# A change to a kernel

A Trainium2 kernel in raw Bass. Each change is traced through the code before it is run; then its result is given, and at the end why.

## The inputs

From the reference program:

~~~python
D_MODEL = 1024
BATCH = 1
SEQ = 256
DEPTH = 1
HEAD_DIM = 64
A_HEADS = 4
B_HEADS = 4
C_HEADS = 8
C_KV_HEADS = 2
A_W = A_HEADS * HEAD_DIM
B_W = B_HEADS * HEAD_DIM
C_QW = C_HEADS * HEAD_DIM
C_KVW = C_KV_HEADS * HEAD_DIM
N_BRANCH = 3
IN_SIZES = (A_W, A_W, A_W, B_W, B_W, B_W, B_HEADS, C_QW, C_KVW, C_KVW, D_MODEL, D_MODEL, D_MODEL)
IN_COLS = sum(IN_SIZES)
MOBA_BLOCK = 256
MOBA_TOPK = 3
Q_BLOCK = 128
WINDOW = 128
NUM_BUCKETS = 32
MAX_DISTANCE = 4096
D_FF = 2816
CONV_WIDTH = 3
EPS = 1e-6
NEG = -1e30
SCALE = HEAD_DIM ** -0.5
MEM_LEN = 256
D_MIX = D_MODEL
D_RWKV = D_MIX // 2
D_CONV = D_MIX - D_RWKV
RWKV_HEAD = 64
RWKV_HEADS = D_RWKV // RWKV_HEAD
CONV_WIDTH_2 = 31
DECAY_LORA = 64
AAA_LORA = 64
MV_LORA = 32
GATE_LORA = 128
XA_HEADS = 4
XA_HEAD_DIM = D_MODEL // XA_HEADS
D_FF_2 = -(-8 * D_MODEL // (3 * 256)) * 256
RMS_EPS = 1e-6
LN_EPS = 1e-5
GN_EPS = 64e-5
DECAY_SCALE = math.exp(-0.5)
N_RWKV_COLS = 3 * D_RWKV + DECAY_LORA + AAA_LORA + GATE_LORA
def setup_inputs(seed=0):
    out = dict(first_inputs(seed))
    for name, value in second_inputs(seed + 1).items():
        if name != "x":
            out[name + "_2"] = value
    return out
def setup_inputs(seed=0):
    import zlib
    import numpy as np
    out = dict(_drawn_inputs(seed))
    spreads = {}
    factors = {'sinks': 3.041, 'conv_b': 2.691, 'conv_ln_b_2': 4.463, 'k_k_2': 7.708, 'lnx_b_2': 5.841}
    for name, (base, spread) in spreads.items():
        noise = np.random.default_rng([zlib.crc32(name.encode()), seed]).standard_normal(out[name].shape)
        drawn = base * np.exp(spread * noise) if base else spread * noise
        out[name] = __import__('jax').numpy.asarray(drawn.astype(out[name].dtype))
    for name, factor in factors.items():
        out[name] = (out[name] * factor).astype(out[name].dtype)
    return out
~~~

## The kernel

This version passes the check below. Parts that the changes do not touch are left out, as marked.

~~~python
import math
from contextlib import ExitStack
import numpy as np
import concourse.bass as bass
from concourse import mybir
F32 = mybir.dt.float32
F32R = mybir.dt.float32r
ALU = mybir.AluOpType
ACT = mybir.ActivationFunctionType
AX = mybir.AxisListType
P = 128
T = 256
# ... lines 13 to 24 left out
CHUNK = 64
# ... lines 26 to 90 left out
LATE_PARTS = (("ident32", 32), ("heads", 32), ("center", P), ("spread", 4 * P))
# ... lines 92 to 117 left out
SEMAPHORES = (
# ... lines 119 to 130 left out
    "lora_in", "lora_ready", "lora_out", "logw_ready", "cum2_ready", "decay_ready", "kk_ready",
# ... lines 132 to 143 left out
        self.engine, self.semaphore, self.count, self.turn, self.per_turn = engine, semaphore, 0, None, 0
# ... lines 145 to 152 left out
def build(nc, x_in, mem_in, weights, fb_w, pairs_vec, vec_in, rows_in, masks_in, late_in, onehot_in, table_in,
          row_small, lora_in, bias_scratch, out):
    with ExitStack() as ctx:
        def sb(name, shape, dt=F32, where=ctx):
            return where.enter_context(nc.sbuf_tensor(name, shape, dt))
        sems = {name: ctx.enter_context(nc.semaphore(name)) for name in SEMAPHORES}
        raw_in = [ctx.enter_context(nc.semaphore(f"raw_in_{s}")) for s in range(RAW)]
        out_freed = [sems["out_freed_0"], sems["out_freed_1"]]
        ps = ctx.enter_context(nc.psum_tensor("ps", [P, 8, 512], F32))
# ... lines 162 to 182 left out
        def m(name):
            at, width = MASKS[name]
            return masks[:, at:at + width]
# ... lines 186 to 224 left out
        wa = xn[:, 1, 0:2 * T].rearrange("p (a n) -> p a n", a=2)
        rs = xn[:, 1, 2 * T:3 * T]
        mg = xn[:, :, :].rearrange("p a n -> p (a n)").rearrange("p (k n) -> p k n", k=KD)
        def mixed_tiles(i):
            if i == IN2["lora"]:
                return (wa[:, 0, :], 12), (wa[:, 1, :], 13)
# ... lines 231 to 234 left out
        lora_w = row_gain[:, :].rearrange("p (a n) -> p a n", a=2)
# ... lines 236 to 246 left out
        def chunk_rows(c):
            return slice(64 * (c % 2), 64 * (c % 2) + 64)
# ... lines 249 to 261 left out
        def banks(b, count):
            return ps[:, b:b + count, :].rearrange("p a n -> p (a n)")
# ... lines 264 to 289 left out
        def _(pool):
# ... lines 291 to 325 left out
            pool.dma_start(lora_w[:, :, :], lora_in).then_inc(sems["lora_in"], 16)
            pool.wait_ge(sems["lora_out"], 3)
# ... lines 328 to 331 left out
        def _(act):
# ... lines 333 to 506 left out
            def mix_base(u, tiles):
                src = unit(u)
                for c, (dst, mu) in enumerate(tiles):
# ... lines 510 to 520 left out
            def lora_sigmoid(j, name, vec_name):
                act.wait_ge(sems["lora_out"], j + 1)
                for t in range(4):
                    A(rt(name, t), banks(2 + 2 * j, 2)[:, t * T:(t + 1) * T], ACT.Sigmoid,
                      bias=vec[:, VEC[vec_name] + t:VEC[vec_name] + t + 1]).then_inc(sems["logw_ready"], 1)
            n0, u0 = FIRST_SLAB["in2"], FIRST_UNIT["in2"]
            for i in range(11):
# ... lines 528 to 533 left out
                if i == 1:
                    wait_unit(u0)
                    A(wa[:, 1, :], wa[:, 1, :], ACT.Sigmoid).then_inc(sems["lora_ready"], 1)
                    A(wa[0:64, 0, :], wa[0:64, 0, :], ACT.Tanh).then_inc(sems["lora_ready"], 1)
                elif i == 3:
                    lora_sigmoid(0, "w", "w0")
                    lora_sigmoid(1, "a", "a0")
                    act.wait_ge(sems["lora_out"], 3)
                    A(rwide("g"), banks(6, 2), ACT.Copy).then_inc(sems["logw_ready"], 1)
# ... lines 543 to 545 left out
                elif i == 6:
# ... lines 547 to 550 left out
                    A(rwide("P"), rwide("P"), ACT.Exp, scale=-DECAY_SCALE).then_inc(sems["decay_ready"], 1)
                    act.wait_ge(sems["kkmax_ready"], 1)
                    A(rs[:, :], rs[:, :], ACT.Sqrt).then_inc(sems["kkrs_ready"], 1)
# ... lines 554 to 557 left out
            def to_token_rows(n, i, b):
                act.wait_ge(sems["tok_ready"], n)
                A(tok[:, i, :, :].rearrange("p a n -> p (a n)"), banks(b, 2), ACT.Copy).then_inc(sems["tok_evac"], 1)
# ... lines 561 to 568 left out
            def memory_until(point):
                while memory_items[0] < MEM_DONE[point]:
                    j = memory_items[0] - 1
                    if j == 2:
                        u = FIRST_UNIT["mem_b"] + 2
                        evacuated(u, A(wa[:, 0, :], unit(u)[:, 0:T], ACT.Sqrt, scale=1.0 / 512, bias=m("ln_eps")))
# ... lines 575 to 581 left out
            A(rwide("Pinv"), banks(6, 2), ACT.Copy).then_inc(sems["mv_evac"], 1)
            for c in range(CHUNKS):
                memory_until(f"r{c}")
                if c > 0:
                    act.wait_ge(sems["y2_mm"], c)
                    for e in range(2):
                        er = slice(64 * e, 64 * e + 64)
# ... lines 589 to 609 left out
            A(rs[:, :], bank(FIRST_UNIT["mem_c"] % 2)[:, 0:T], ACT.Sqrt, scale=1.0 / HD, bias=m("gn_eps"))\
# ... lines 611 to 620 left out
            sumsq("y1", lambda t: banks(4 + 2 * t, 2), acc_tile("out2"))
# ... lines 622 to 668 left out
            sumsq("y3", lambda t: banks(4 + 2 * t, 2), acc_tile("wo2"))
# ... lines 670 to 693 left out
            sumsq("y5", lambda t: banks(4 + 2 * t, 2), acc_tile("down2"))
        @block.vector
        def _(dve):
# ... lines 697 to 824 left out
            for qt, cols in enumerate((slice(0, P), slice(P, 384))):
# ... lines 826 to 886 left out
            def add_acc(name):
                for t in range(TT):
# ... lines 889 to 892 left out
                    V.tensor_tensor(x[:, t, :], x[:, t, :], banks(4 + 2 * t, 2), ALU.add).then_inc(sems["x_ready"], 1)
# ... lines 894 to 973 left out
            def mix_shifted(i):
# ... lines 975 to 977 left out
                for c, (dst, mu) in enumerate(mixed_tiles(i)):
# ... lines 979 to 984 left out
            for i in range(11):
# ... lines 986 to 1004 left out
                        do(V.tensor_tensor_scan(out=rt("P", t), data0=m("scan"), data1=rt("w", t), initial=0.0,
                                                op0=ALU.mult, op1=ALU.add))
# ... lines 1007 to 1017 left out
                elif i == 6:
                    dve.wait_ge(sems["kksum_ready"], 1)
                    V.tensor_scalar(rs[:, :], ps[:, 3, 0:T], 1e-24, None, ALU.max).then_inc(sems["kkmax_ready"], 1)
                elif i == 7:
                    dve.wait_ge(sems["kkrs_ready"], 1)
                    V.reciprocal(rs[:, :], rs[:, :]).then_inc(sems["kkinv_ready"], 1)
# ... lines 1024 to 1026 left out
                    do(V.tensor_copy(pc[:, :, :], r4("P")[:, :, CHUNK - 1:T:CHUNK]))
                elif i == 8:
                    dve.wait_ge(sems["kkb_ready"], 2)
                    do(V.tensor_tensor(rwide("kk"), rwide("kk"), banks(2, 2), ALU.mult))
# ... lines 1031 to 1050 left out
            def masked(i):
                dst, mask = products[i]
                dve.wait_ge(sems["prod1_ready"], i + 1)
                V.tensor_tensor(dst, banks(4 if i else 2, 2).rearrange("p (u n) -> p u n", u=16),
# ... lines 1055 to 1057 left out
            def first_inverse(dst, q, got, mask, signal):
                us = slice(8 * q, 8 * q + 8)
# ... lines 1060 to 1073 left out
            for level in range(1, LEVELS):
                for q in range(2):
                    us = slice(8 * q, 8 * q + 8)
# ... lines 1077 to 1083 left out
                if level == LEVELS - 1:
                    dve.wait_ge(sems["bonus_ready"], 1)
                    V.tensor_tensor(rwide("v"), banks(4, 2), rwide("v"), ALU.mult).then_inc(sems["bonus_evac"], 1)
                    splits(n_b + 2)
                for q in range(2):
                    us = slice(8 * q, 8 * q + 8)
# ... lines 1090 to 1094 left out
                for q in range(2):
                    us = slice(8 * q, 8 * q + 8)
# ... lines 1097 to 1106 left out
            for c in range(CHUNKS):
                rows, mt = chunk_rows(c), c // 2
# ... lines 1109 to 1123 left out
                V.tensor_scalar(u_side[rows, :, :, :].rearrange("p e t n -> p e (t n)"), ps[rows, 4:6, T:2 * T], -1.0, None,
# ... lines 1125 to 1146 left out
                elif c == 1:
                    u = FIRST_UNIT["mem_b"] + 2
                    wait_unit(u)
                    do(V.reciprocal(wa[:, 0, :], wa[:, 0, :]))
                    settle()
                    V.tensor_tensor(cacc[:, :, :], cacc[:, :, :], wa[:, 0, :].unsqueeze(1).broadcast_to([P, 4, T]),
# ... lines 1153 to 1156 left out
            V.tensor_tensor(rwide("w"), rwide("w"), banks(6, 2), ALU.add).then_inc(sems["ysum_ready"], 1)
# ... lines 1158 to 1162 left out
            for half in range(2):
                span = slice(half * 512, half * 512 + 512)
# ... lines 1165 to 1167 left out
            V.reciprocal(rs[:, :], rs[:, :]).then_inc(sems["ginv_ready"], 1)
            splits(n_o + 1)
            for half in range(2):
                span = slice(half * 512, half * 512 + 512)
# ... lines 1172 to 1182 left out
            def add_normed(name, acc, gain):
                dve.wait_ge(sems["row_gain_in"], 16 * (gain + 1))
                for t in range(TT):
                    do(V.scalar_tensor_tensor(out=xn[:, t, :], in0=banks(4 + 2 * t, 2), scalar=inverse_rms(name, t),
# ... lines 1187 to 1254 left out
        def _(pe):
            mm = nc.tensor.matmul
# ... lines 1257 to 1266 left out
            def three(dst, left, right, first, last):
                mm(dst, left[0], right[0], start=first, stop=False)
                mm(dst, left[0], right[1], start=False, stop=False)
                return mm(dst, left[1], right[0], start=False, stop=last)
            def features(n, u, fill, turn=0, tiles=2, between=None):
                bank_free(u, turn)
                hi, lo = slab(n, turn)
                for c in range(tiles):
                    if c and between:
                        between()
                    for k in range(KD):
                        if fill is not None and c == 0:
                            operand(fill, k)
                        w = slice(k * T + c * P, k * T + (c + 1) * P)
# ... lines 1281 to 1296 left out
            def token_products(name, left, ready, then=None):
                n0, count = FIRST_SLAB[name], dict(STAGE_SLABS)[name]
                for i in range(count):
                    hi, lo = slab(n0 + i)
                    ready(i)
                    for t in range(TT):
                        for kk in range(2):
                            k = 2 * i + kk
                            a = [part[:, k, t * P:(t + 1) * P] for part in left]
                            for half in range(2):
                                w = slice(kk * D + half * 512, kk * D + half * 512 + 512)
# ... lines 1308 to 1315 left out
            def token_narrow(n, u, first, width, between=None):
                hi, lo = slab(n)
                at = 0 if width == T else T
                for t in range(TT):
                    if t and between:
                        between()
                    for k in range(KD):
                        w = slice(k * T + first, k * T + first + width)
# ... lines 1324 to 1330 left out
            mm(ps[0:4, 6, 0:BIAS_ROW], table[:, 0:4], onehot[:, 0, :], start=True, stop=True)
            mm(ps[0:8, 7, 0:BIAS_ROW], table[:, 4:12], onehot[:, 1, :], start=True, stop=True)\
# ... lines 1333 to 1343 left out
            def forget_gates():
                pe.wait_ge(sems["fb_split"], 1)
                pe.wait_ge(sems["bias_row_ready"], 2)
                for k in range(KD):
                    w = slice(4 * k, 4 * k + 4)
# ... lines 1349 to 1351 left out
            def forget_sums():
                pe.wait_ge(sems["cum_row_ready"], 1)
                pe.wait_ge(sems["scores_freed"], 2)
                for t in range(TT):
                    last = mm(ps[:, 2, 4 * t:4 * t + 4], forget[:, 3, t * P:(t + 1) * P], ident[0:4, 0:4], start=True,
                              stop=True)
                last.then_inc(sems["cum_ready"], 1)
            def scores(g, after):
# ... lines 1360 to 1362 left out
                for pair in range(2):
                    qtile, ktile = {"A": (pair, 2 + pair), "B": (4 + pair, 6 + pair), "C": (8 + 2 * (g - 2) + pair, 12)}[kind]
                    for qt, cols in enumerate((slice(0, P), slice(P, 384))):
                        for i in range(2):
                            rows = slice(64 * i, 64 * i + 64)
                            last = mm(ps[:, 2 + 2 * pair + i, cols], qkT[rows, qtile, qt * P:(qt + 1) * P],
                                      qkT[rows, ktile, 0:(qt + 1) * P], start=True, stop=True)
# ... lines 1370 to 1378 left out
            def weighted_values(o):
# ... lines 1380 to 1383 left out
                for t, cols in enumerate((slice(0, T), slice(T, 384))):
                    for i in range(2):
                        col = {"A": 128 * pair + 64 * i, "B": 256 + 128 * pair + 64 * i, "C": 512 + 64 * i}[HEAD_GROUPS[g][0]]
                        last = mm(ps[64 * i:64 * i + 64, 6 + o % 2, t * P:T], v_tok[:, t, col:col + 64],
# ... lines 1388 to 1409 left out
            qkv_slab(6)
            qkv_slab(7)
            qkv_slab(8, transposed(1))
            values(1)
            scores(2, u0 + 7)
            def gate_slab(i, between=None):
                n, u = gate_place(i)
                used(features(n, u, None, between=between))
            def project(branch):
                stage, depth = "proj_" + "abc"[branch], (2, 2, 4)[branch]
                n, u, width = FIRST_SLAB[stage], FIRST_UNIT[stage], (D, D, 512)[branch]
                for q in range(4):
                    if q == 0 or branch == 2 and q == 2:
                        hi, lo = slab(n + q // 2)
                    bank_free(u + q)
                    at = q % 2 if branch == 2 else q
                    for c in range(2):
                        for k in range(depth):
                            w = slice(k * width + (2 * at + c) * P, k * width + (2 * at + c + 1) * P)
                            last = three(ps[:, (u + q) % 2, c * T:(c + 1) * T], (hi[:, w], lo[:, w]),
                                         (oT_hi[:, 2 * branch + k, :], oT_lo[:, 2 * branch + k, :]), k == 0, k == depth - 1)
                    used(last) if UNIT_SIGNAL[u + q][0] == "slab_used" else unit_done(last)
            for i in range(3):
                gate_slab(i)
            gate_slab(3, transposed(2))
            values(2)
            scores(3, u0)
            pe.wait_ge(sems["oT_lo_ready"], 2)
            project(0)
            for i in range(4, 7):
                gate_slab(i)
            gate_slab(7, transposed(3))
            values(3)
            pe.wait_ge(sems["oT_lo_ready"], 4)
            project(1)
            for i in range(8, 12):
                gate_slab(i)
            pe.wait_ge(sems["oT_lo_ready"], 8)
            project(2)
            hT = (hT_hi, hT_lo)
            token_products("w_o", hT, lambda i: operand(FILL["merged"], 2 * i + 1))
            transposes("ln2")
            def feed_loop(name, fill):
                n0, u0 = FIRST_SLAB[name], FIRST_UNIT[name]
                for j in range(2):
                    used(features(n0 + j, u0 + j, fill if j == 0 else None))
                with pe.Fori(0, (PAIRS - 1) // 2) as turn:
                    for j in range(2, 6):
                        used(features(n0 + j, u0 + j, None, turn))
            gT = (gT_hi, gT_lo)
            feed_loop("up", FILL["ln2"])
            def down_ready(i):
                if i == 5:
                    for u in (FIRST_UNIT["mem_a"] - 2, FIRST_UNIT["mem_a"] - 1):
                        pe.wait_ge(out_freed[u % 2], u // 2 + 1)
                    transposes("mem")
                pe.wait_ge(sems["g_lo_ready"], i + 1)
            def memory_slab(i):
                n, u = mem_place(i)
                bank_free(u)
                hi, lo = slab(n)
                for c in range(2):
                    for k in range(KD):
                        part = slice(c * P, (c + 1) * P)
                        if i < 4:
                            w = slice(k * T + c * P, k * T + (c + 1) * P)
                            left, right = (hi[:, w], lo[:, w]), (hTm_hi[:, k, :], hTm_lo[:, k, :])
                        else:
                            w = slice(k * T, (k + 1) * T)
                            left, right = (hTm_hi[:, k, part], hTm_lo[:, k, part]), (hi[:, w], lo[:, w])
                        last = three(ps[:, u % 2, c * T:(c + 1) * T], left, right, k == 0, k == KD - 1)
                        if c == 1 and k == KD - 1:
                            used(last)
                        yield
            token_products("down", gT, down_ready)
            operand(FILL["mem"], KD - 1)
            for i in range(MEM_A):
                for _ in memory_slab(i):
                    pass
            transposes("g0")
# ... lines 1490 to 1507 stand in the diff
            def to_tokens(b, name):
                for mt in range(TT):
                    for t in range(4):
                        last = nc.tensor.transpose(ps[:, b + mt, t * P:(t + 1) * P], rt(name, t)[:, mt * P:(mt + 1) * P],
                                                   ident)
                last.then_inc(sems["tok_ready"], 1)
            def convolve():
                pe.wait_ge(sems["taps_ready"], PE_TILES)
                u = FIRST_UNIT["in2"] + IN2["value"][0]
                pe.wait_ge(out_freed[u % 2], u // 2 + 1)
                for t in range(PE_TILES):
                    for r in range(TAPS_PER_GROUP):
                        for i in range(4):
                            for j in range(TAP_GROUPS):
                                tap = TAPS_PER_GROUP * j + r
                                if tap == TAPS:
                                    continue
                                rows = slice(32 * i, 32 * i + 32)
                                last = mm(ps[32 * j:32 * j + 32, 4 + i, t * T:t * T + T], tap_diag[t][rows, tap, :],
                                          glu[rows, t, tap:tap + T], start=(r == 0),
                                          stop=(r == TAPS_PER_GROUP - 1 or tap == TAPS - 1))
                last.then_inc(sems["conv_mm"], 1)
            def conv_totals():
                pe.wait_ge(sems["conv_evac"], 4)
                for i in range(4):
                    last = mm(ps[32 * i:32 * i + 32, 4, :], m("ident32"), partial[:, i, :], start=True, stop=True)
                last.then_inc(sems["conv_sum"], 1)
            n0, u0 = FIRST_SLAB["in2"], FIRST_UNIT["in2"]
            pe.wait_ge(sems["late_in"], 16)
            for i in range(11):
                used(features(n0 + i, u0 + i, FILL["g0"] if i == 0 else None))
                if i == 2:
                    loras()
                elif i == 6:
                    pe.wait_ge(sems["kksq_ready"], 1)
                    head_rows(3, "r", "kksum_ready")
                elif i == 7:
                    pe.wait_ge(sems["logw_ready"], 9)
                    convolve()
                elif i == 8:
                    pe.wait_ge(sems["kkinv_ready"], 1)
                    spread(2, "kkb_ready")
                    conv_totals()
            def pair_products(i):
                left, right = (("beta", "kk"), ("k", "kk"), ("k", "r"), ("beta", "r"))[i]
                for t in range(4):
                    for mt in range(TT):
                        for e in range(2):
                            for half in range(2):
                                rows, cols = slice(64 * e, 64 * e + 64), slice((2 * mt + half) * CHUNK, (2 * mt + half + 1) * CHUNK)
                                at = (2 * t + mt) * CHUNK
                                last = mm(ps[64 * half:64 * half + 64, (4 if i else 2) + e, at:at + CHUNK],
                                          rt(left, t)[rows, cols], rt(right, t)[rows, cols], start=True, stop=True)
                last.then_inc(sems["prod1_ready"], 1)
            def blockwise(b, left, right, into_turned, from_turned, signal):
                for j in range(8):
                    for q in range(2):
                        for r in range(2):
                            rows, to = chunk_rows(r + q * from_turned), chunk_rows(r + q * into_turned)
                            last = mm(ps[to, b + q, j * CHUNK:(j + 1) * CHUNK], left[rows, 8 * q + j, :],
                                      right(rows, 8 * q + j), start=True, stop=True)
                        if j == 7:
                            last.then_inc(sems[signal], 1)
            def stacked(a):
                return lambda rows, u: a[rows, u, :]
            def conv_moment(u, src):
                bank_free(u)
                for t in range(4):
                    last = mm(ps[:, u % 2, 0:T], ones_all, src[:, t, :], start=(t == 0), stop=(t == 3))
                unit_done(last)
            def memory_groups():
                pe.wait_ge(sems["cacc_ready"], PE_TILES)
                pe.wait_ge(sems["conv_dve"], 1)
                conv_moment(u0 + 11, cacc)
                yield
                for j in range(MEM_B):
                    if j == 2:
                        pe.wait_ge(sems["csq_ready"], 1)
                        conv_moment(FIRST_UNIT["mem_b"] + 2, csq)
                        yield
# ... lines 1588 to 1595 left out
            for t in range(4):
                for mt in range(TT):
                    for half in range(2):
                        cols, at = slice((2 * mt + half) * CHUNK, (2 * mt + half + 1) * CHUNK), (2 * t + mt) * CHUNK
                        last = mm(ps[chunk_rows(half + 1), 4, at:at + CHUNK], rt("beta", t)[64:128, cols],
# ... lines 1601 to 1605 left out
            blockwise(2, LT, lambda rows, u: m("ident_st")[rows, :], 0, 0, "l_mm")
# ... lines 1607 to 1609 left out
            for level in range(1, LEVELS):
# ... lines 1611 to 1622 left out
                else:
                    pe.wait_ge(sems["rk_ready"], 1)
                    for t in range(4):
                        last = mm(banks(4, 2)[:, t * T:(t + 1) * T], ones_head, rt("Pprev", t), start=True, stop=True)
# ... lines 1627 to 1638 left out
            for c in range(CHUNKS):
                mt, rows = c // 2, chunk_rows(c)
                for t, e in heads:
                    at = (2 * t + e) * 64
                    last = mm(ps[turned_rows(c, e), 6 + e, (4 * mt + t) * 64:(4 * mt + t + 1) * 64],
                              by_k[rows, 8 * e + 2 * t + mt, :], tok[rows, 0, mt, at:at + 64], start=True, stop=True)
# ... lines 1645 to 1647 left out
            for c in range(CHUNKS):
                mt, rows = c // 2, chunk_rows(c)
                chunk = slice(c * CHUNK, (c + 1) * CHUNK)
                if c > 0:
# ... lines 1652 to 1654 left out
                    for t, e in heads:
                        last = mm(ps[turned_rows(c, e), 2 + e, t * 64:(t + 1) * 64], rt("kk", t)[64 * e:64 * e + 64, chunk],
# ... lines 1657 to 1660 left out
                for t, e in heads:
                    turned = turned_rows(c, e)
                    last = mm(ps[rows, 4 + e, T + t * 64:T + (t + 1) * 64], tt_st[turned, 8 * e + 2 * t + mt, :],
                              r_side[turned, e, t, :], start=True, stop=True)
                last.then_inc(sems["u_mm"], 1)
                if c > 0:
                    for t, e in heads:
                        er = slice(64 * e, 64 * e + 64)
                        last = mm(ps[er, 2 + e, T + t * CHUNK:T + (t + 1) * CHUNK], state[er, c % 2, t, :],
# ... lines 1670 to 1673 left out
                if c < CHUNKS - 1:
                    for t, e in heads:
                        at, er = (2 * t + e) * 64, slice(64 * e, 64 * e + 64)
                        mm(ps[er, 5, t * HD:(t + 1) * HD], tok[rows, 1, mt, at:at + 64], tok[rows, 0, mt, at:at + 64],
                           start=True, stop=False)
                        last = mm(ps[er, 5, t * HD:(t + 1) * HD], tok[rows, 2, mt, at:at + 64], u_side[rows, e, t, :],
                                  start=False, stop=True)
                    last.then_inc(sems["s_mm"], 1)
                for t, e in heads:
                    at, er, u = (2 * t + e) * 64, slice(64 * e, 64 * e + 64), 8 * e + 2 * t + mt
                    dst = banks(6, 2)[er, t * T + c * CHUNK:t * T + (c + 1) * CHUNK]
                    mm(dst, tok[rows, 0, mt, at:at + 64], by_kr[rows, u, :], start=True, stop=False)
                    last = mm(dst, u_side[rows, e, t, :], by_br[rows, u, :], start=False, stop=True)
# ... lines 1687 to 1690 left out
            for t in range(4):
                last = mm(banks(2, 2)[:, t * T:(t + 1) * T], m("center"), rt("w", t), start=True, stop=True)
# ... lines 1693 to 1697 left out
            def out_ready(i):
                if i == 1:
                    pe.wait_ge(sems["ginv_ready"], 1)
                    spread(2, "gb_ready")
# ... lines 1702 to 1710 left out
            def cross_scores(h):
# ... lines 1712 to 1714 left out
                for qt in range(TT):
                    for j in range(2):
                        last = mm(ps[:, 2 + h % 2, qt * T:(qt + 1) * T], q2T[:, 2 * h + j, qt * P:(qt + 1) * P],
# ... lines 1718 to 1726 left out
            def cross_values(h):
                pe.wait_ge(sems["xpT_evac"], h + 1)
                for j in range(2):
                    for mt in range(TT):
                        last = mm(ps[:, CROSS_OUT[h], j * T:(j + 1) * T], vm[:, mt, (2 * h + j) * P:(2 * h + j + 1) * P],
# ... lines 1732 to 1757 left out
def shape_constants():
    j, i = np.arange(P)[:, None], np.arange(P)[None, :]
    same = j // CHUNK == i // CHUNK
# ... lines 1761 to 1770 left out
    parts["spread"] = np.concatenate([j == 32 * t + i // HD for t in range(4)], axis=1)
# ... lines 1772 to 1784 left out
    for kind, allowed in enumerate((dist >= 0, (dist >= 0) & (dist < P))):
        onehot[np.where(allowed, bucket, NUM_BUCKETS), kind, np.arange(BIAS_ROW)] = np.where(allowed, 1.0, NEG)
    return masks, late, onehot
def kernel(**inputs):
# ... lines 1789 to 1793 left out
    def rows(w):
# ... lines 1795 to 1804 left out
    weights = np.concatenate([
        columns(w_in[:, 0:1536]), columns(w_in[:, 2052:2308]), columns(qc), gates[0:4],
        rows(v["w_pa"][0]), gates[4:8], rows(v["w_pb"][0]), gates[8:12], w_pc.transpose(2, 1, 0, 3).reshape(2, P, SLAB), rows(v["w_o"][0]),
        interleaved(up), rows(v["w_down"][0]),
        kv[:MEM_A], in2[[10, 3, 1, 6, 7, 2, 0, 4, 5, 8, 9]], kv[MEM_A:MEM_A + MEM_B], rows(v["w_out_2"][0]),
        kv[MEM_A + MEM_B:], columns(v["wq_2"][0]), rows(v["wo_2"][0]),
        interleaved(gu), rows(v["w_down_2"][0])])
# ... lines 1812 to 1838 left out
~~~

## The check

Each version is built for the chip and then run in the instruction-level simulator with its race detector on. The run must end, and the outputs must be finite and agree with the reference within bounds. A version can fail by a data race, a semaphore race, a deadlock, NaN or inf, wrong values, a read of memory that it has not written, or a refusal by the build. The simulator fills memory that was never written with NaN and refuses most reads of bytes that still belong to an earlier tile.

## Change 1, to the kernel above

~~~diff
--- before.py
+++ after.py
@@ -1490,18 +1490,24 @@
             def loras():
                 pe.wait_ge(sems["lora_in"], 16)
                 pe.wait_ge(sems["lora_ready"], 2)
-                for i, (rows, j) in enumerate(((slice(0, 64), 0), (slice(64, 128), 0), (slice(0, 128), 1))):
-                    for t in range(4):
-                        last = mm(banks(2 + 2 * i, 2)[:, t * T:(t + 1) * T], lora_w[rows, j, t * P:(t + 1) * P],
-                                  wa[rows, j, :], start=True, stop=True)
-                    last.then_inc(sems["lora_out"], 1)
+                def product(i, rows, j, t):
+                    return mm(banks(2 + 2 * i, 2)[:, t * T:(t + 1) * T], lora_w[rows, j, t * P:(t + 1) * P],
+                              wa[rows, j, :], start=True, stop=True)
+                for t in range(4):
+                    last = [product(i, slice(64 * i, 64 * i + 64), 0, t) for i in range(2)]
+                for i in range(2):
+                    last[i].then_inc(sems["lora_out"], 1)
+                for t in range(4):
+                    last = product(2, slice(0, 128), 1, t)
+                last.then_inc(sems["lora_out"], 1)
             def head_rows(b, name, signal):
                 for t in range(4):
                     last = mm(ps[32 * t:32 * t + 32, b, 0:T], m("heads"), rt(name, t), start=True, stop=True)
                 last.then_inc(sems[signal], 1)
             def spread(b, signal):
-                for t in range(4):
-                    last = mm(banks(b, 2)[:, t * T:(t + 1) * T], m("spread")[:, t * P:(t + 1) * P], rs[:, :],
+                for t in (0, 2, 1, 3):
+                    rows = slice(64 * (t // 2), 64 * (t // 2) + 64)
+                    last = mm(banks(b, 2)[:, t * T:(t + 1) * T], m("spread")[rows, t * P:(t + 1) * P], rs[rows, :],
                               start=True, stop=True)
                     if t % 2:
                         last.then_inc(sems[signal], 1)
~~~

### Trace

1. The diff by hunk.
- `loras()`: the products of `i = 0` and `i = 1` now alternate over `t`, followed by four products of `i = 2`. It touches `lora_w`, `wa`, PSUM banks 2 to 7 and `lora_out`.
- The increments of `lora_out` for the first two products are attached after both `t = 3` matmuls have been emitted.
- `spread(b, signal)`: order is `(0, 2, 1, 3)`, and both operands are cut to 64 partitions. It touches `m("spread")`, `rs`, banks `b` and `b + 1`, and `kkb_ready` or `gb_ready`.

2. Operands of `loras()`. The old table was `(0:64, j=0)`, `(64:128, j=0)`, `(0:128, j=1)`. The new calls give `slice(64 * i, 64 * i + 64), 0` for `i` = 0 and 1, which is 0:64 and 64:128, and `slice(0, 128), 1` for `i = 2`. Column slices `t * P:(t + 1) * P` are unchanged. Each destination `banks(2 + 2 * i, 2)[:, t * T:(t + 1) * T]` receives the same product as before.

3. Do alternating row tiles meet in one PSUM bank? The Trainium skill's PSUM page says different row tiles may not write one bank at the same time.
- `t = 0`: `i = 0` writes bank 2, columns 0:256, from rows 0:64. `i = 1` writes bank 4, columns 0:256, from rows 64:128.
- `t = 1`: bank 2, columns 256:512, and bank 4, columns 256:512.
- `t = 2`: bank 3 and bank 5, columns 0:256.
- `t = 3`: bank 3 and bank 5, columns 256:512.

Banks 2 and 3 only see the lower row tile, and banks 4 and 5 only the upper one. The full-height product then goes to banks 6 and 7. No two row tiles share a bank, since `2 + 2 * i` separates them.

4. Are banks 4 and 5 still free, now that they are written earlier? The only waits are `pe.wait_ge(sems["lora_in"], 16)` and `pe.wait_ge(sems["lora_ready"], 2)`, both ahead of every product in the old and new forms. No wait stood between the groups, so no protection was dropped by moving bank 4 forward. Inputs: `lora_ready` reaches 2 only after both the Sigmoid of `wa[:, 1, :]` and the Tanh of `wa[0:64, 0, :]`, and it is awaited before the first product. Rows 64:128 of `wa[:, 0, :]` come from the mixing code under the same wait.

5. The counts of `lora_out`. PE order ends `product(0, t=3)`, `product(1, t=3)`, then four of `i = 2`. The list `last` is rebound each trip, so after the loop it holds the two `t = 3` instructions. Increments: 1 on `product(0, t=3)`, 2 on `product(1, t=3)`, 3 on the last `i = 2` product. The total stays 3, as `pool.wait_ge(sems["lora_out"], 3)` and the ScalarE wait expect.

6. Can count 1 arrive with bank 2 or 3 unfinished, or come from the upper tile first? The TensorE page states that matmuls complete in program order even across row groups. Hence `product(0, t=3)` finishes before `product(1, t=3)`, and count 1 covers all of banks 2 and 3. `lora_sigmoid(0, ...)` waits for `j + 1 = 1` and reads `banks(2, 2)`, while PE may still write bank 5, 6 or 7. `lora_sigmoid(1, ...)` waits for 2 and reads `banks(4, 2)`, complete at `product(1, t=3)`. The Copy of `banks(6, 2)` waits for 3. Engines never share a bank here. The increment is attached to the matmul object itself, not to a trailing nop, so attaching it one instruction later in Python does not move it.

7. Does `spread` drop nonzero rows? The constant is `j == 32 * t + i // HD` with `i` from 0 to 127. `HD`'s definition is left out, but `RWKV_HEAD = 64` and the `1.0 / HD` of the group norm point to 64, so `i // HD` is 0 or 1.
- `t = 0`: nonzero rows 0 and 1, kept 0:64.
- `t = 1`: rows 32 and 33, kept 0:64.
- `t = 2`: rows 64 and 65, kept 64:128.
- `t = 3`: rows 96 and 97, kept 64:128.

The dropped rows multiply `rs` by zero only, so the sums are the same. Both operands start at the same partition, 0 or 64, and the output starts at partition 0 over 128 partitions. The same form is already present in `rt("beta", t)[64:128, cols]`, and the skill places row tiles at 0/32/64/96. `rs[rows, :]` and `m("spread")[rows, ...]` are plain slices of dimension 0.

8. Banks in `spread(2, ...)`. Order 0, 2, 1, 3 writes bank 2 low half, bank 3 low half, bank 2 high half, bank 3 high half. The row tiles are lower, upper, lower, upper. Bank 2 only gets the lower tile and bank 3 only the upper. The `start=True` of `t = 1` clears written-bits of bank 2 but not the data of `t = 0`; each product is a single matmul, so nothing later accumulates onto it.

9. Signals in `spread`. `if t % 2` fires at `t = 1` and `t = 3`, positions three and four. After the first, `t = 0` and `t = 1` are finished, so bank 2 is whole; after the second, bank 3 is whole. Would the order `(0, 2, 1, 3)` let a first-half reader see a missing `t = 1`? No, the signal sits on `t = 1`. The reader of `kkb_ready` waits for 2 and takes `banks(2, 2)`. The reader of `gb_ready` is left out; by `half` with `span` of 512 columns, count 1 still stands for bank 2 and count 2 for bank 3, the same meaning as before.

10. Neighbours of `spread`. Before the first call, `head_rows(3, ...)` wrote bank 3 at full height, and `kkinv_ready` follows DVE's read of it through the chain `kksum_ready`, `kkmax_ready`, `kkrs_ready`. `features` writes banks 0 and 1. `conv_totals()` after it writes bank 4. In the second call the neighbours printed are the `center` products on banks 2 and 3, which must be consumed before `ginv_ready` for `rs` to exist. So full-height and half-height writes in bank 2 or 3 are separated by semaphores. `rs` rows: `head_rows` fills all four 32-partition strips, and `rs[:, :]` is written whole by `V.reciprocal`, whose increment is awaited before the products.

11. Weighing. Values, counts and bank ownership all keep their meaning. The riskiest access is the upper-tile product of `t = 2` issued between the two lower-tile products of bank 2. It closes on `banks(b, 2)[:, t * T:(t + 1) * T]` with `rows = slice(64 * (t // 2), ...)`: the half of the rows and the bank are chosen by the same `t // 2`. The remaining doubt is in the left-out consumer of `gb_ready`. The forecast is that the version passes.

Verdict before the run: it passes the check (chance of passing: 94 in 100).

### Result

The version passed the check. It also gave the right result on a Trainium2 chip.

## Why change 1 passed

A near version failed with a data race:

~~~text
PsumBankConflict: PSUM bank conflict (core 0): PE WRITE(ps) and the earlier PE WRITE(ps) both use PSUM bank 2, partitions 0-31, and nothing orders them: the earlier instruction is PE instruction #3637 and engine PE is only synchronized with PE instructions through #3340. PSUM collision: two Tensor Engine matmuls from different row tiles (stationary operands at SBUF partitions 0 and 32, tiling mode 32x128) write the same PSUM bank quadrant (partitions 0-127 and 0-127) without ordering. The PE array runs different row tiles of one tiling mode concurrently; on trn2 this is NRT error 1004 (PSUM_COLLISION) at 4 or more fp32 columns per matmul and silently wrong sums at 1-2 columns.
[cut]
~~~

From that version to this one:

~~~diff
--- before.py
+++ after.py
@@ -1507,5 +1507,5 @@
             def spread(b, signal):
                 for t in (0, 2, 1, 3):
-                    rows = slice(32 * t, 32 * t + 32)
+                    rows = slice(64 * (t // 2), 64 * (t // 2) + 64)
                     last = mm(banks(b, 2)[:, t * T:(t + 1) * T], m("spread")[rows, t * P:(t + 1) * P], rs[rows, :],
                               start=True, stop=True)
~~~

The tightest place is `spread`, where four matmuls fill two PSUM banks from two row tiles. The PSUM skill page gives the rule: TensorE writes from different row tiles of one tiling mode may not be in one bank and quadrant at once, and queue order does not separate them. With `rows = slice(64 * (t // 2), 64 * (t // 2) + 64)`, `t = 0` and `t = 1` use rows 0:64 and land in bank 2; `t = 2` and `t = 3` use rows 64:128 and land in bank 3. The bank of `banks(b, 2)[:, t * T:(t + 1) * T]` also follows `t // 2`, so each bank has one row tile. The cut rows of `m("spread")` are zero, so the sums keep their value.

The near version had `rows = slice(32 * t, 32 * t + 32)`. There `t = 0` (partition 0) and `t = 1` (partition 32) both write bank 2. The message names exactly that: stationary operands at SBUF partitions 0 and 32, tiling mode 32x128, bank 2, nothing ordering them. The order `(0, 2, 1, 3)` only puts one matmul between them and orders nothing.

`loras()` obeys the same rule: rows 0:64 go to banks 2 and 3, rows 64:128 to banks 4 and 5, the full-height product to banks 6 and 7.

The trace in hindsight. The forecast was right. Step 8 decided it: bank 2 gets only the lower row tile and bank 3 only the upper, which is where the near version collides. Step 3 does the same for `loras()`. Steps 5, 6 and 9 recount to three `lora_out` increments in program order and two in `spread`. Steps 7 and 10 rested on left-out lines: `HD` was inferred to be 64, and the reads between the `center` products and the second `spread` are not printed. Step 9 inferred the reader of `gb_ready`, and step 4 the fill of `wa` rows 64:128. The result settles these doubts for this version.

To carry over. When a change cuts a matmul's contraction to fewer partitions, list for each matmul its row tile and its destination bank, and check that no bank and quadrant gets writes from two row tiles of one tiling mode without a wait or an explicit drain between them; interleaving the issue order does not replace it.
